# A change to a kernel

A Trainium2 kernel in Tile for eight cores. Each change is traced through the code before it is run; then its result is given, and at the end why.

## The inputs

From the reference program:

~~~python
D_MODEL = 2048
BATCH = 1
SEQ = 256
DEPTH = 1
N_META = 16
HEAD_DIM = 64
MIX_WIDTH = D_MODEL
RWKV_WIDTH = MIX_WIDTH // 2
SB_WIDTH = MIX_WIDTH - RWKV_WIDTH
RWKV_HEADS = RWKV_WIDTH // HEAD_DIM
SB_HEADS = SB_WIDTH // HEAD_DIM
DECAY_LORA = 64
ICLR_LORA = 64
GATE_LORA = 160
RWKV_COLS = 3 * RWKV_WIDTH + DECAY_LORA + ICLR_LORA + GATE_LORA
SB_COLS = 3 * SB_WIDTH
IN_COLS = RWKV_COLS + SB_COLS
D_FF = ((8 * D_MODEL // 3 + 255) // 256) * 256
CONV_WIDTH = 3
SB_BLOCK = 128
DEEPNORM_ALPHA = (2.0 * DEPTH) ** 0.25
DEEPNORM_BETA = (8.0 * DEPTH) ** -0.25
LN_EPS = 1e-5
GN_EPS = 64e-5
RMS_EPS = 1e-6
kernel_name = "hymba_rwkv7_stickbreak_deepnorm_convffn"
_first_inputs = setup_float32
_narrow_inputs = setup_float32
~~~

The reference program's inputs, by name, type and shape, before any split over the cores:

~~~text
x: bfloat16 [1, 256, 2048]
meta_tokens: bfloat16 [16, 2048]
emb_ln_g: bfloat16 [2048]
emb_ln_b: bfloat16 [2048]
w_in: bfloat16 [1, 2048, 6432]
rwkv_mu: bfloat16 [1, 3360]
rwkv_w0: bfloat16 [1, 1024]
rwkv_w2: bfloat16 [1, 64, 1024]
rwkv_a0: bfloat16 [1, 1024]
rwkv_a2: bfloat16 [1, 64, 1024]
rwkv_g2: bfloat16 [1, 160, 1024]
rwkv_k_k: bfloat16 [1, 1024]
rwkv_k_a: bfloat16 [1, 1024]
rwkv_r_k: bfloat16 [1, 16, 64]
rwkv_gn_g: bfloat16 [1, 1024]
rwkv_gn_b: bfloat16 [1, 1024]
sb_norm_g: bfloat16 [1, 1024]
w_out: bfloat16 [1, 2048, 2048]
ln1_g: bfloat16 [1, 2048]
ln1_b: bfloat16 [1, 2048]
ffn_w_up: bfloat16 [1, 2048, 11264]
ffn_conv_w: bfloat16 [1, 3, 5632]
ffn_conv_b: bfloat16 [1, 5632]
ffn_w_down: bfloat16 [1, 5632, 2048]
ln2_g: bfloat16 [1, 2048]
ln2_b: bfloat16 [1, 2048]
~~~

## The kernel

This version passes the check below. Parts that the changes do not touch are left out, as marked.

~~~python
import math
import ml_dtypes
import numpy as np
import concourse.bass as bass
import concourse.tile as tile
from concourse import mybir
AF = mybir.ActivationFunctionType
OP = mybir.AluOpType
BF = mybir.dt.bfloat16
F32 = mybir.dt.float32
GR = [list(range(8))]
T = 272
T0 = 14
N1 = T - T0
ALPHA = 2.0 ** 0.25
LAM = math.exp(-0.5)
CH = [(0, 96), (96, 192), (192, 272)]
D_FF = 5632
FF = 704
def input_shard_spec():
    A = ("core_a", "core_b", "hbm")
    return {
        "rwkv_w0": (None, A), "rwkv_a0": (None, A), "rwkv_k_k": (None, A), "rwkv_k_a": (None, A),
        "rwkv_gn_g": (None, A), "rwkv_gn_b": (None, A), "sb_norm_g": (None, A),
        "rwkv_w2": (None, None, A), "rwkv_a2": (None, None, A), "rwkv_g2": (None, None, A),
        "rwkv_r_k": (None, A, None), "w_out": (None, None, A),
        "ffn_conv_w": (None, None, A), "ffn_conv_b": (None, A), "ffn_w_down": (None, A, None),
    }
class _Consts:
    def __init__(self):
        self.cols, self.off, self.n = [], {}, 0
    def add(self, name, a):
        b = np.zeros((128, a.shape[1]), np.float32)
        b[: a.shape[0]] = a
        self.off[name] = (self.n, a.shape[1])
        self.cols.append(b)
        self.n += a.shape[1]
    def table(self):
        return np.concatenate(self.cols, axis=1)
def _consts():
# ... lines 41 to 67 left out
    return c, f
def kernel(tc, ins, outs):
    _kernel(tc, ins, outs)
def _kernel(tc, ins, outs, dbg=None):
    nc = tc.nc
    V, S, G, P = nc.vector, nc.scalar, nc.gpsimd, nc.tensor
# ... lines 74 to 77 left out
    with tc.sbuf_pool(name="sb", bufs=1) as pool, tc.psum_pool(name="ps", bufs=1) as pp, tc.manual_schedule():
        def sb(name, shape, dt=BF, tag=None, bufs=None):
            if tag is None:
                return pool.tile(shape, dt, name=name)
            return pool.tile(shape, dt, name=name, tag=tag, bufs=bufs)
        def ps(shape=(128, 512), dt=F32, tag="ps"):
            return pp.tile(list(shape), dt, name=tag, tag=tag, bufs={"ps": 4, "pz": 2, "pj": 2}[tag])
        def dump(name, ap):
            if dbg is not None and name in dbg:
                nc.sync.dma_start(out=dbg[name][:], in_=ap)
        pid = nc.sync.partition_id()
# ... lines 89 to 95 left out
        rA, rB, rC, rD = sb("rA", [32, 128]), sb("rB", [32, 128]), sb("rC", [64, 128]), sb("rD", [32, 128])
# ... lines 97 to 99 left out
        CF = sb("cf", [128, cf.n], F32)
# ... lines 101 to 105 left out
        W = {}
        Wall = sb("Wall", [128, 6, 16, 128], tag="big", bufs=1)
        CB = sb("cb", [128, cb.n])
        def loadw(n, o):
            W[n] = Wall[:, len(W)]
            nc.sync.dma_start(out=W[n], in_=w_in[:, bass.ds(pid * 128 + o, 128)].rearrange("(k p) n -> p k n", p=128))
        C = lambda n: CB[0:96 if n[0] in "ml" else 128, cb.off[n][0]: cb.off[n][0] + cb.off[n][1]]
        Cf = lambda n: CF[:, cf.off[n][0]: cf.off[n][0] + cf.off[n][1]]
        idt = sb("idt", [128, 128])
        ident = idt[:]
        G.memset(ident, 1.0)
        G.affine_select(ident, ident, [[1, 128]], OP.is_equal, 0.0, base=0, channel_multiplier=-1)
        V.memset(rB[:], 0.0)
        V.memset(rC[:], 0.0)
        V.memset(rD[:], 0.0)
        eps = sb("eps", [128, 5], F32)
        V.memset(eps[:, 0:1], 1e-5)
        V.memset(eps[:, 1:2], 64e-5)
        V.memset(eps[:, 2:3], 1e-6)
        V.memset(eps[:, 4:5], 40.0)
        V.memset(eps[:, 3:4], 8 * math.log(2.0))
        mu = ins["rwkv_mu"]
        w2a2 = sb("w2a2", [128, 128])
        G.dma_start(out=rB[0:3, :], in_=mu[0, 0:3072].rearrange("(k c) -> k c", c=1024)[:, bass.ds(pidg * 128, 128)])
        G.dma_start(out=rB[3:5, :], in_=mu[0, 3072:3328].rearrange("(k p) -> k p", p=128))
        for r, n in ((5, "rwkv_w0"), (6, "rwkv_a0"), (7, "rwkv_k_k"), (8, "rwkv_k_a")):
            G.dma_start(out=rB[r:r + 1, :], in_=ins[n][0:1, :])
        G.dma_start(out=rB[9:10, 0:32], in_=mu[0:1, 3328:3360])
        G.dma_start(out=w2a2[0:64, :], in_=ins["rwkv_w2"][0])
        G.dma_start(out=w2a2[64:128, :], in_=ins["rwkv_a2"][0])
        nc.sync.dma_start(out=CB[:], in_=tab[:, :])
        G.memset(Wall[0:1, 0, 0, 0:1], 0.0)
        loadw("k", 1024)
        loadw("r", 0)
        loadw("v", 2048)
        loadw("sq", 3360)
        loadw("sk", 4384)
        loadw("sv", 5408)
        nc.sync.dma_start(out=rD[0:1, :], in_=ins["rwkv_r_k"][0:1, :, :].rearrange("a h d -> a (h d)"))
        for r, n in ((1, "rwkv_gn_g"), (2, "rwkv_gn_b"), (3, "sb_norm_g")):
            nc.sync.dma_start(out=rD[r:r + 1, :], in_=ins[n][0:1, :])
        g2 = sb("g2", [128, 2, 128])
        nc.sync.dma_start(out=g2[:, 0, :], in_=ins["rwkv_g2"][0, 0:128, :])
        nc.sync.dma_start(out=g2[0:32, 1, :], in_=ins["rwkv_g2"][0, 128:160, :])
        wo = sb("wo", [128, 16, 256])
        nc.sync.dma_start(out=wo[:], in_=ins["w_out"][0].rearrange("(k p) n -> p k n", p=128))
        wu = sb("wu", [128, 16, 1408])
        w_up = ins["ffn_w_up"][0]
        nc.sync.dma_start(out=wu[:, :, 0:704], in_=w_up[:, bass.ds(pid * FF, FF)].rearrange("(k p) n -> p k n", p=128))
        nc.sync.dma_start(out=wu[:, :, 768:1408], in_=w_up[:, bass.ds(pid * FF + D_FF, 640)].rearrange("(k p) n -> p k n", p=128))
        nc.sync.dma_start(out=wu[:, :, 704:768], in_=w_up[:, bass.ds(pid * FF + D_FF + 640, 64)].rearrange("(k p) n -> p k n", p=128))
        nc.sync.dma_start(out=rC[0:16, :], in_=ins["ln1_g"][0, :].rearrange("(k p) -> k p", p=128))
        nc.sync.dma_start(out=rC[16:32, :], in_=ins["ln1_b"][0, :].rearrange("(k p) -> k p", p=128))
        for i in range(3):
            nc.sync.dma_start(out=rC[32 + 6 * i: 37 + 6 * i, :], in_=ins["ffn_conv_w"][0, i, 0:640].rearrange("(k p) -> k p", p=128))
            nc.sync.dma_start(out=rC[37 + 6 * i: 38 + 6 * i, 0:64], in_=ins["ffn_conv_w"][0, i:i + 1, 640:704])
        nc.sync.dma_start(out=rC[50:55, :], in_=ins["ffn_conv_b"][0, 0:640].rearrange("(k p) -> k p", p=128))
        nc.sync.dma_start(out=rC[55:56, 0:64], in_=ins["ffn_conv_b"][0:1, 640:704])
        nc.sync.dma_start(out=rC[56:58, :], in_=ins["ln1_g"][0, bass.ds(pid * 256, 256)].rearrange("(k p) -> k p", p=128))
        st = sb("st", [128, 9, 6], F32)
        mv = sb("mv", [128, 3, 2], F32)
        rstd = sb("rstd", [128, 3], F32)
        nmr = sb("nmr", [128, 3], F32)
        def rs_nm(i):
            S.activation(rstd[:, i:i + 1], mv[:, i, 1:2], AF.Ln, bias=eps[:, 0:1])
            S.activation(rstd[:, i:i + 1], rstd[:, i:i + 1], AF.Exp, scale=-0.5)
        def nrm(i, *aps):
            V.scalar_tensor_tensor(nmr[:, i:i + 1], mv[:, i, 0:1], -1.0, rstd[:, i:i + 1], OP.mult, OP.mult)
            for ap in aps:
                V.tensor_scalar(ap, ap, rstd[:, i:i + 1], nmr[:, i:i + 1], OP.mult, OP.add)
        hTf = sb("hT", [128, 16, T + 2], tag="hT", bufs=1)
        hT = hTf[:, :, 2:T + 2]
        TP = 288
        cs = sb("cs", [128, 3, 97], F32)
        sg = sb("sg", [128, TP], F32)
        km, rm = sb("km", [128, TP], F32), sb("rm", [128, TP], F32)
        rn, aa = sb("rn", [128, TP], F32, "q1", 1), sb("aa", [128, TP], F32)
        vm = sb("vm", [128, TP])
        for t_ in (sg, km, rm, rn, aa, vm):
            G.memset(t_[:, T:TP], 0.0)
        V.memset(cs[:, :, 0:1], 0.0)
        wm = ps(tag="pj")
        for i in range(12):
            P.matmul(wm[:], lhsT=ident, rhs=x0[:, 512 * (i % 4):512 * (i % 4) + 512], start=True, stop=True)
        for c in range(4):
            V.bn_stats(st[:, c, :], x0[:, 512 * c:512 * c + 512])
        V.bn_aggr(mv[:, 0, :], st[:, 0:4, :])
        rs_nm(0)
        junk = hTf[:].rearrange("p k t -> p (k t)")[:, 0:1024]
        ac = sb("ac", [128, 2], F32)
        S.activation(junk, x1[:, 1024:2048], AF.Identity, scale=1.0 / 2048, accum_out=ac[:, 0:1])
        S.activation(junk, x1[:, 1024:2048], AF.Square, scale=2048.0 ** -0.5, accum_out=ac[:, 1:2])
        for c in range(2):
            V.bn_stats(st[:, 4 + c, :], x1[:, 512 * c:512 * c + 512])
        G.memset(hTf[:, :, 0:2], 0.0)
        V.bn_aggr(mv[:, 1, :], st[:, 4:6, :])
        V.bn_stats(st[:, 8, :], xm[:])
# ... lines 203 to 206 left out
        mp = ps(tag="pj")
        P.matmul(mp[:, 0:2], lhsT=Cf("avg8"), rhs=me[:], start=True, stop=True)
        rp = ps([128, 1024], BF, "pz")
# ... lines 210 to 218 left out
        KT = ((0, 3), (3, 6), (6, 9), (9, 13), (13, 16))
        pts = []
        for i, (k0, k1) in enumerate(KT):
            pt = ps([128, 4, 256], BF, "ps" if i < 4 else "pj")
# ... lines 223 to 225 left out
        wm = ps(tag="pz")
# ... lines 227 to 241 left out
        pm = ps([128, 1024], BF, "pz")
# ... lines 243 to 260 left out
        dump("hT", hT[:])
        rp2 = ps([128, 1024], BF, "pj")
        P.transpose(rp2[:, 0:32], rB[:], ident[0:32, 0:32])
        colB = sb("colB", [128, 32], F32)
        V.tensor_copy(colB[:], rp2[:, 0:32])
# ... lines 266 to 268 left out
        V.tensor_scalar(omm[:, 6:7], colB[:, 8:9], -1.0, 1.0, OP.mult, OP.add)
        colD = sb("colD", [128, 32], F32)
        colC = sb("colC", [128, 64], F32)
        def allgather(dst, src, pat="R p f -> S p R f"):
            with tc.collective(replica_groups=GR, shared_outs=[dst], sems=1) as cc:
                (r,) = cc.sems
                inc = cc.remote_dma_broadcast_einops(dst, src, remote_sem=r, repeat=pat)
                cc.wait_inc(r, inc, acquire=[dst])
        def proj(a, w, lo, n, ks=range(16)):
            for k in ks:
                P.matmul(a[0:n, 0:T], lhsT=w[:, k, lo:lo + n], rhs=hT[:, k, :], start=k == 0, stop=k == 15)
            return a
        def mixa(t, a, i, n, eng):
            if eng == "act":
                S.activation(t[0:n, 0:T], a[0:n, 0:T], AF.Identity, scale=omm[0:n, i:i + 1])
            else:
                V.tensor_scalar(t[0:n, 0:T], a[0:n, 0:T], omm[0:n, i:i + 1], None, OP.mult)
        def mixb(t, a, i, n, o=None):
            o = t if o is None else o
            m = colB[0:n, i:i + 1] if i < 5 else colD[0:n, 4:5]
            V.scalar_tensor_tensor(o[0:n, 1:T], a[0:n, 0:T - 1], m, t[0:n, 1:T], OP.mult, OP.add)
        yrw = sb("yrw", [128, N1])
        ysb = sb("ysb", [128, N1])
        gg = sb("gg", [128, T])
        qT, kT = sb("qT", [128, T]), sb("kT", [128, T])
        vt = sb("vt", [128, 3, 128])
        VK = (0, 128, 144)
        def projs():
            for n, dst in (("sq", qT), ("sk", kT)):
                a = ps(tag="pj")
                for j in range(0, 16, 4):
                    proj(a, W[n], 0, 128, range(j, j + 4))
                    yield
                if n == "sq":
                    S.mul(dst[:], a[:, 0:T], 0.125)
                else:
                    S.copy(dst[:], a[:, 0:T])
            for i in range(3):
                a = ps(tag="pj")
                for j in range(0, 16, 8):
                    for k in range(j, j + 8):
                        P.matmul(a[:, 0:128], lhsT=hT[:, k, VK[i]:VK[i] + 128], rhs=W["sv"][:, k, :], start=k == 0, stop=k == 15)
                    yield
                S.copy(vt[:, i, :], a[:, 0:128])
            a = ps(tag="pj")
            P.matmul(a[:, 0:T], lhsT=g2[:, 0, :], rhs=LG[:, :, 0, :], start=True, stop=False)
            P.matmul(a[:, 0:T], lhsT=g2[0:32, 1, :], rhs=LG[0:32, :, 1, :], start=False, stop=True)
            yield
            S.copy(gg[:], a[:, 0:T])
            state["gg"] = True
        def attn():
            HD = (slice(0, 64), slice(64, 128))
            z, e, s0, A0 = [], [], [], []
            W1 = T + 160
            def scores(d, st):
                a = ps(tag="pz")
                P.matmul(a[:, 0:T], lhsT=kT[d, 0:128], rhs=qT[d, :], start=True, stop=False)
                P.matmul(a[:, T:T + 144], lhsT=kT[d, 128:256], rhs=qT[d, 128:T], start=False, stop=False)
                P.matmul(a[:, T + 144:W1], lhsT=kT[d, 144:272], rhs=qT[d, 256:T], start=False, stop=st)
                return a
            def mask(t):
                for o in (0, T):
                    G.affine_select(t[:, o:o + 128], t[:, o:o + 128], [[1, 128]], OP.is_gt, 0.0, base=0, channel_multiplier=-1)
                l = t[:, T + 144:W1]
                G.affine_select(l, l, [[1, 16]], OP.is_gt, 0.0, base=112, channel_multiplier=-1)
                G.affine_select(l, l, [[0, 16]], OP.is_ge, 0.0, base=-112, channel_multiplier=1)
            for h in range(2):
                z.append(scores(HD[h], True))
                e.append(sb("e%d" % h, [128, W1], F32, "fgt", 2))
                s0.append(sb("s0%d" % h, [128, W1], BF, "fsv", 2))
                A0.append(sb("a0%d" % h, [128, W1], BF, "fsl", 2))
            yield
            for h in range(2):
                S.activation(e[h][:], z[h][:, 0:W1], AF.Relu, scale=-1.0, bias=eps[:, 4:5])
                yield
                S.activation(e[h][:], e[h][:], AF.Exp, scale=-1.0, bias=eps[:, 4:5])
                yield
                S.activation(e[h][:], e[h][:], AF.Ln, bias=1.0)
                yield
            for h in range(2):
                V.tensor_tensor(s0[h][:], z[h][:, 0:W1], e[h][:], OP.max)
                yield
                mask(s0[h])
            yield
            Z = []
            for h in range(2):
                a = scores(HD[h], False)
                s1, s2 = s0[h][:, T:T + 144], s0[h][:, T + 144:W1]
                P.matmul(a[:, 0:T], lhsT=C("ntri"), rhs=s0[h][:, 0:T], start=False, stop=False)
                P.matmul(a[:, 128:T], lhsT=C("nones"), rhs=s1, start=False, stop=False)
                P.matmul(a[:, 256:T], lhsT=C("nones"), rhs=s2, start=False, stop=False)
                P.matmul(a[:, T:W1], lhsT=C("ntri"), rhs=s0[h][:, T:W1], start=False, stop=False)
                P.matmul(a[:, T + 128:T + 144], lhsT=C("nones"), rhs=s2, start=False, stop=True)
                Z.append(a)
                yield
            for h in range(2):
                S.activation(A0[h][:], Z[h][:, 0:W1], AF.Exp)
                yield
                mask(A0[h])
            yield
            po = ps(tag="pz")
            for h in range(2):
                d = HD[h]
                P.matmul(po[d, 0:T], lhsT=vt[:, 0, d], rhs=A0[h][:, 0:T], start=True, stop=False)
                P.matmul(po[d, 128:T], lhsT=vt[:, 1, d], rhs=A0[h][:, T:T + 144], start=False, stop=False)
                P.matmul(po[d, 256:T], lhsT=vt[:, 2, d], rhs=A0[h][:, T + 144:W1], start=False, stop=True)
                yield
            osq = sb("osq", [128, T])
            S.activation(osq[:], po[:, 0:T], AF.Square)
            yield
            pv = ps(tag="pj")
            P.matmul(pv[:, 0:T], lhsT=C("blk64"), rhs=osq[:], start=True, stop=True)
            yield
            ors = sb("ors", [128, T], F32)
            S.activation(ors[:], pv[:, 0:T], AF.Ln, bias=eps[:, 2:3])
            S.activation(ors[:], ors[:], AF.Exp, scale=-0.5)
            yield
            V.scalar_tensor_tensor(ysb[:], po[:, T0:T], colD[:, 3:4], ors[:, T0:T], OP.mult, OP.mult)
            dump("ysb", ysb[:])
        state = {}
        sproj, sattn = projs(), attn()
        def pump(which="ab"):
            if "a" in which:
                next(sproj, None)
            if "b" in which:
                next(sattn, None)
        l1 = sb("l1", [128, T], F32, "q2", 1)
        a1 = proj(ps(), wl, 0, 128)
        hO = sb("hO", [128, 16, 35])
        G.tensor_copy(hO[:], hTf[:, :, bass.ds(pidg * 34 + 1, 35)])
        mixa(l1, a1, 3, 128, "act")
        mixb(l1, a1, 3, 128)
        pg = ps(tag="pj")
        lo_ = sb("lo", [128, 2, 34], F32)
        lgo = sb("lgo", [128, 2, 34])
        G.memset(lgo[:, 1, :], 0.0)
        GN = ((128, 128), (256, 32))
        for j, (o, n) in enumerate(GN):
            for k in range(16):
                P.matmul(pg[0:n, 35 * j:35 * j + 35], lhsT=wl[:, k, o:o + n], rhs=hO[:, k, :], start=k == 0, stop=k == 15)
# ... lines 409 to 417 left out
        px = ps(tag="pz")
        P.matmul(px[:, 0:T], lhsT=w2a2[0:64, :], rhs=la[0:64, :], start=True, stop=True)
        S.activation(sg[:, 0:T], px[:, 0:T], AF.Sigmoid, bias=colB[:, 5:6])
        pa = ps(tag="pz")
# ... lines 422 to 429 left out
        mixa(km, ak, 1, 128, "dve")
        mixb(km, ak, 1, 128)
        ksq = sb("ksq", [128, T])
        S.activation(ksq[:], km[:, 0:T], AF.Square, scale=colB[:, 7:8])
        ar = proj(ps(), W["r"], 0, 128, range(13))
        pk = ps(tag="pz")
        P.matmul(pk[:, 0:T], lhsT=C("blk"), rhs=ksq[:], start=True, stop=True)
        proj(ar, W["r"], 0, 128, range(13, 16))
        E = sb("E", [128, 3, 97], F32)
        Ei = sb("Ei", [128, 3, 96], F32)
        S.activation(Ei[:], cs[:, :, 1:97], AF.Exp, scale=LAM)
        S.activation(E[:], cs[:], AF.Exp, scale=-LAM)
        V.tensor_scalar(rn[:, 0:T], pk[:, 0:T], 1e-24, 65536.0, OP.max, OP.mult)
        t1 = sb("t1", [128, TP], F32)
        G.tensor_scalar(t1[:], aa[:], colB[:, 8:9], omm[:, 6:7], OP.mult, OP.add)
        kp = sb("kp", [128, TP], F32)
        G.tensor_tensor(kp[:], km[:], t1[:], OP.mult)
        S.activation(rn[:, 0:T], rn[:, 0:T], AF.Ln)
        S.activation(rn[:, 0:T], rn[:, 0:T], AF.Exp, scale=-0.5, bias=eps[:, 3:4])
        mixa(rm, ar, 0, 128, "act")
        r3 = lambda ap: ap.rearrange("p (c t) -> p c t", c=3)
        G.tensor_tensor(r3(aa[:]), r3(aa[:]), Ei[:], OP.mult)
        kE, kA = sb("kE", [128, TP], F32), sb("kA", [128, TP], F32)
        KR = sb("KR", [128, 2, TP])
        BK = sb("BK", [128, 2, TP])
# ... lines 455 to 457 left out
        V.tensor_tensor(BK[:, 0, :], kA[:], rn[:], OP.mult)
        G.tensor_tensor(r3(BK[:, 1, :]), r3(kp[:]), Ei[:], OP.mult)
        LG = sb("LG", [128, 8, 2, 34])
        allgather(LG[:].rearrange("p r a t -> p r (a t)"), lgo[:].rearrange("p a t -> p (a t)"))
        av_ = proj(ps(), W["v"], 0, 128)
        vm32 = sb("vm32", [128, T], F32)
        mixa(vm32, av_, 2, 128, "act")
        rk = sb("rk", [128, T])
        rkw = sb("rkw", [128, 128])
        pump("a")
        pump("a")
        NH = 96
        CS = [(0, 96), (96, 192), (192, 288)]
        GA, XN, XT, NI, TK, RH = [], [], [], [], [], []
        for c, (a, b) in enumerate(CS):
            nx = sb("nx%d" % c, [96, 2, 2, 96])
            xt_ = sb("xt%d" % c, [96, 2, 96])
            for h in range(2):
                d = slice(64 * h, 64 * h + 64)
                pq = ps()
                P.matmul(pq[0:96, 0:96], lhsT=BK[d, 0, a:b], rhs=KR[d, 0, a:b], start=True, stop=True)
                P.matmul(pq[0:96, 96:192], lhsT=KR[d, 0, a:b], rhs=BK[d, 0, a:b], start=True, stop=True)
                V.tensor_tensor(nx[:, h].rearrange("p s t -> p (s t)"), pq[0:96, 0:192], C("m2"), OP.mult)
            nf = nx[:].rearrange("p h s t -> p (h s) t")
            if c == 0:
                V.tensor_tensor(nf, nf, C("id4")[0:96].rearrange("p (s t) -> p s t", s=4), OP.add)
            else:
                G.affine_select(nf, nf, [[0, 4], [1, 96]], OP.not_equal, 1.0, base=0, channel_multiplier=-1)
            NI.append(nx[:, :, 0, :]); XN.append(nx[:, :, 1, :]); XT.append(xt_[:])
            if c == 1:
                pd = ps([128, 1024], BF, "pz")
                P.transpose(pd[:, 0:32], rD[:], ident[0:32, 0:32])
                S.copy(colD[:], pd[:, 0:32])
            if c != 1:
                V.tensor_tensor(xt_[:], nx[:, :, 0, :], C("lv1t").unsqueeze(1).broadcast_to([96, 2, 96]), OP.mult)
            if c == 1:
                mixb(vm32, av_, 2, 128, vm)
                G.tensor_copy(vm[:, 0:1], vm32[:, 0:1])
                V.tensor_tensor(xt_[:], nx[:, :, 0, :], C("lv1t").unsqueeze(1).broadcast_to([96, 2, 96]), OP.mult)
            pump("a")
            pump("a")
        def gram2(c):
            a, b = CS[c]
            ga = sb("ga%d" % c, [96, 2, 3, 96])
            for h in range(2):
                d = slice(64 * h, 64 * h + 64)
                pq = ps()
                P.matmul(pq[0:96, 0:96], lhsT=BK[d, 0, a:b], rhs=KR[d, 1, a:b], start=True, stop=True)
                P.matmul(pq[0:96, 96:288], lhsT=BK[d, 1, a:b], rhs=KR[d, :, a:b], start=True, stop=True)
                V.tensor_tensor(ga[:, h].rearrange("p s t -> p (s t)"), pq[0:96, 0:288], C("m3"), OP.mult)
            GA.append(ga)
            pq = ps()
            for h in range(2):
                d = slice(64 * h, 64 * h + 64)
                P.matmul(pq[0:96, d], lhsT=ga[:, h, 1, :], rhs=TK[c][:, 0, d], start=True, stop=True)
            rh = sb("rh%d" % c, [96, 128])
            S.copy(rh[:], pq[0:96, 0:128])
            RH.append(rh)
        def toks(c):
            a, b = CS[c]
            pt = ps()
            nt = 4 if c else 3
            for i, (x, w) in enumerate(((vm[:], C("cen")), (BK[:, 0, :], ident), (BK[:, 1, :], ident), (KR[:, 0, :], ident))[:nt]):
                P.matmul(pt[0:96, 128 * i:128 * i + 128], lhsT=x[:, a:b], rhs=w, start=True, stop=True)
            tk = sb("tk%d" % c, [96, nt, 128])
            S.copy(tk[:].rearrange("p a b -> p (a b)"), pt[0:96, 0:128 * nt])
            TK.append(tk)
        for li, m in enumerate((2, 4, 8, 16, 32, 64)):
            PB = []
            for c in range(3):
                pq = ps()
                for h in range(2):
                    P.matmul(pq[0:96, h * 96:h * 96 + 96], lhsT=NI[c][:, h, :], rhs=XN[c][:, h, :], start=True, stop=True)
                pbt = sb("pb%d_%d" % (m, c), [96, 2, 96], BF, "pb%d" % c, 2)
                V.tensor_tensor(pbt[:], pq[0:96, 0:192].rearrange("p (h t) -> p h t", h=2), C("lv%d" % m).unsqueeze(1).broadcast_to([96, 2, 96]), OP.mult)
                PB.append(pbt)
            if li == 0:
                mixb(rm, ar, 0, 128)
                V.tensor_tensor(r3(KR[:, 1, :]), r3(rm[:]), E[:, :, 1:97], OP.mult)
                G.tensor_tensor(rk[:], rm[:, 0:T], kp[:, 0:T], OP.mult)
                G.tensor_scalar(rkw[:], C("blk"), colD[:, 0:1], None, OP.mult)
            pump("a")
            for c in range(3):
                pbt = PB[c]
                pr = ps()
                if m < 64:
                    for h in range(2):
                        P.matmul(pr[0:96, h * 192:h * 192 + 96], lhsT=XT[c][:, h, :], rhs=pbt[:, h, :], start=True, stop=True)
                        P.matmul(pr[0:96, h * 192 + 96:h * 192 + 192], lhsT=pbt[:, h, :], rhs=XT[c][:, h, :], start=True, stop=True)
                    xn_ = sb("x%d_%d" % (m, c), [96, 2, 2, 96], BF, "xl%d" % c, 2)
                    (S.copy if c != 1 else V.tensor_copy)(xn_[:].rearrange("p h z t -> p (h z t)"), pr[0:96, 0:384])
                    XN[c], XT[c] = xn_[:, :, 0, :], xn_[:, :, 1, :]
                else:
                    for h in range(2):
                        P.matmul(pr[0:96, h * 96:h * 96 + 96], lhsT=pbt[:, h, :], rhs=XT[c][:, h, :], start=True, stop=True)
                    xn_ = sb("x%d_%d" % (m, c), [96, 2, 96])
                    (S.copy if c != 1 else V.tensor_copy)(xn_[:].rearrange("p h t -> p (h t)"), pr[0:96, 0:192])
                    XT[c] = xn_[:]
            pump("b")
            if li < 3:
                toks(li)
            if 2 <= li < 5:
                gram2(li - 2)
            if li < 2:
                pump("a")
            pump("b")
            if li >= 2:
                pump("b")
        py = ps(tag="pz")
        bon = sb("bon", [128, T], F32)
        ysq = sb("ysq", [128, T])
        grs = sb("grs", [128, T], F32, "q2", 1)
        gt = sb("gt", [128, T], F32, "q3", 1)
        HS = (slice(0, 64), slice(64, 128))
        def outs_(c, u, S_):
            a, b = CS[c]
            for h, d in enumerate(HS):
                P.matmul(py[d, a:b], lhsT=TK[c][:, 0, d], rhs=GA[c][:, h, 2, :], start=True, stop=False)
                P.matmul(py[d, a:b], lhsT=u[:, d], rhs=GA[c][:, h, 0, :], start=False, stop=c == 0)
            if c:
                P.matmul(py[:, a:b], lhsT=S_[:], rhs=KR[:, 1, a:b], start=False, stop=True)
        def bonus():
            pb = ps(tag="pj")
            P.matmul(pb[:, 0:T], lhsT=rkw[:], rhs=rk[:], start=True, stop=True)
            V.tensor_tensor(bon[:], pb[:, 0:T], vm[:, 0:T], OP.mult)
            G.tensor_scalar(bon[:], bon[:], colD[:, 2:3], None, OP.add)
            G.tensor_tensor(bon[:], bon[:], gg[:], OP.mult)
        def gnorm(a, b):
            S.activation(ysq[:, a:b], py[:, a:b], AF.Square)
            V.scalar_tensor_tensor(gt[:, a:b], py[:, a:b], colD[:, 1:2], gg[:, a:b], OP.mult, OP.mult)
            yield
            pv = ps(tag="pj")
            P.matmul(pv[:, 0:b - a], lhsT=C("blk64"), rhs=ysq[:, a:b], start=True, stop=True)
            S.activation(grs[:, a:b], pv[:, 0:b - a], AF.Ln, bias=eps[:, 1:2])
            S.activation(grs[:, a:b], grs[:, a:b], AF.Exp, scale=-0.5)
            yield
            lo = max(a, T0)
            V.tensor_tensor(gt[:, lo:b], gt[:, lo:b], grs[:, lo:b], OP.mult)
            V.tensor_tensor(yrw[:, lo - T0:b - T0], gt[:, lo:b], bon[:, lo:b], OP.add)
        def wmat(c):
            pw = ps()
            for h, d in enumerate(HS):
                P.matmul(pw[d, 0:96], lhsT=TK[c][:, 3, d], rhs=XT[c][:, h, :], start=True, stop=True)
            wt = sb("wt%d" % c, [128, 96])
            S.copy(wt[:], pw[:, 0:96])
            return wt
        def upre(c):
            pu = ps()
            for h, d in enumerate(HS):
                P.matmul(pu[0:96, d], lhsT=XT[c][:, h, :], rhs=RH[c][:, d], start=h == 0, stop=c == 0 and h == 1)
            return pu
        def ufin(c, pu):
            u = sb("u%d" % c, [96, 128])
            V.tensor_scalar(u[:], pu[0:96, 0:128], -1.0, None, OP.mult)
            return u
        def spre(c, S_):
            pS = ps()
            P.matmul(pS[:, 0:128], lhsT=TK[c][:, 2, :], rhs=TK[c][:, 0, :], start=True, stop=False)
            if S_ is not None:
                P.matmul(pS[:, 0:128], lhsT=ident, rhs=S_[:], start=False, stop=False)
            return pS
        def sfin(c, pS, u):
            P.matmul(pS[:, 0:128], lhsT=TK[c][:, 1, :], rhs=u[:], start=False, stop=True)
            s2 = sb("S%d" % c, [128, 128])
            V.scalar_tensor_tensor(s2[:], pS[:, 0:128], E[:, c, 96:97], C("blk"), OP.mult, OP.mult)
            return s2
        pu0 = upre(0)
        u0 = ufin(0, pu0)
        pS0 = spre(0, None)
        w1 = wmat(1)
        pu1 = upre(1)
        S0 = sfin(0, pS0, u0)
        w2 = wmat(2)
        pump("ab")
        while "gg" not in state:
            pump("a")
        P.matmul(pu1[0:96, 0:128], lhsT=w1[:], rhs=S0[:], start=False, stop=True)
        u1 = ufin(1, pu1)
        bonus()
        pu2 = upre(2)
        pS1 = spre(1, S0)
        outs_(0, u0, None)
        pump("b")
        S1 = sfin(1, pS1, u1)
        outs_(1, u1, S0)
        gnA = gnorm(0, 192)
        next(gnA)
        P.matmul(pu2[0:96, 0:128], lhsT=w2[:], rhs=S1[:], start=False, stop=True)
        u2 = ufin(2, pu2)
        pump("b")
        next(gnA)
        outs_(2, u2, S1)
        gnB = gnorm(192, T)
        next(gnB)
        next(gnA, None)
        next(gnB)
        next(gnB, None)
        for _ in range(40):
            pump("ab")
        dump("yrw", yrw[:])
        ES = sb("ES", [128, 2, 8, N1], tag="es", bufs=1)
        esb, erw = ES[:, 0], ES[:, 1]
        NA = 192 - T0
        def gather(pairs):
            with tc.collective(replica_groups=GR, shared_outs=[d for d, _, _ in pairs], sems=len(pairs)) as cc:
                incs = [cc.remote_dma_broadcast_einops(d, x, remote_sem=r, repeat=pat) for r, (d, x, pat) in zip(cc.sems, pairs)]
                for r, i, (d, _, _) in zip(cc.sems, incs, pairs):
                    cc.wait_inc(r, i, acquire=[d])
        PAT = "R p f -> S p R f"
        gather([(esb, ysb[:], PAT), (erw[:, :, 0:NA], yrw[:, 0:NA], PAT), (erw[:, :, NA:N1], yrw[:, NA:N1], PAT)])
        pc_ = ps([128, 1024], BF, "pj")
        P.transpose(pc_[:, 0:64], rC[:], ident[0:64, 0:64])
        V.tensor_copy(colC[:], pc_[:, 0:64])
        U = sb("U", [128, 8, 2, N1 + 2], tag="wl", bufs=1)
        G.tensor_copy(U[:, :, :, N1:N1 + 1], colC[:, 0:16].rearrange("p (r m) -> p r m", m=2).unsqueeze(3))
        G.tensor_copy(U[:, :, :, N1 + 1:N1 + 2], colC[:, 16:32].rearrange("p (r m) -> p r m", m=2).unsqueeze(3))
        ub, uq, ug = sb("ub", [128, 2, N1]), sb("uq", [128, 2, N1]), sb("ug", [128, 2, N1])
        hown = sb("hown", [128, 2, N1])
        V.tensor_copy(hown[:], hTf[:, bass.ds(pidv * 2, 2), T0 + 2:T + 2])
        onesb = sb("onesb", [128, 128])
        V.memset(onesb[:], 1.0)
        wm = ps(tag="pj")
        for i in range(9):
            P.matmul(wm[:], lhsT=ident, rhs=hTf[:].rearrange("p k t -> p (k t)")[:, 0:512], start=True, stop=True)
        wa = [ps(), ps()]
        for m in range(2):
            for k in range(8, 16):
                P.matmul(wa[m][:, 0:N1], lhsT=wo[:, k, 128 * m:128 * m + 128], rhs=esb[:, k - 8, :], start=k == 8, stop=False)
        for m in range(2):
            for k in range(8):
                P.matmul(wa[m][:, 0:NA], lhsT=wo[:, k, 128 * m:128 * m + 128], rhs=erw[:, k, 0:NA], start=False, stop=False)
        for m in range(2):
            for k in range(8):
# ... lines 691 to 694 left out
        strow = sb("strow", [1, 2, 2 * N1])
        for i, t in enumerate((ub, uq)):
            a = ps()
            for m in range(2):
                P.matmul(a[0:1, 0:N1], lhsT=onesb[:, 0:1], rhs=t[:, m, :], start=m == 0, stop=m == 1)
            S.copy(strow[:, 0, i * N1:(i + 1) * N1], a[0:1, 0:N1])
            V.tensor_tensor(strow[:, 1, i * N1:(i + 1) * N1], a[0:1, 0:N1], strow[:, 0, i * N1:(i + 1) * N1], OP.subtract)
        S8 = sb("S8", [8, 4 * N1])
        gather([(U[:, :, 0, 0:N1], ug[:, 0, :], PAT), (U[:, :, 1, 0:N1], ug[:, 1, :], PAT), (S8[:], strow[:].rearrange("p a f -> p (a f)"), "R p f -> S (R p) f")])
        wd = sb("wd", [128, 6, 2048], tag="big", bufs=1)
        G.memset(wd[0:1, 0, 0:1], 0.0)
        nc.sync.dma_start(out=wd[:, 0:5, :], in_=ins["ffn_w_down"][0, 0:640, :].rearrange("(k p) n -> p k n", p=128))
        nc.sync.dma_start(out=wd[0:64, 5, :], in_=ins["ffn_w_down"][0, 640:704, :])
        bc = {}
        for n in ("ln1_g", "ln1_b", "ln2_g", "ln2_b"):
            bc[n] = sb("bc_" + n, [128, 512])
            for g in range(4):
                nc.sync.dma_start(out=bc[n][32 * g:32 * g + 32, :], in_=ins[n][0:1, 512 * g:512 * g + 512].broadcast_to([32, 512]))
        S8v = S8[:].rearrange("p (a i f) -> p a i f", a=2, i=2)
        mean, rs1, mr1 = sb("mean", [128, T], F32, "q5", 1)[:, 0:N1], sb("rs1", [128, T], F32, "q6", 1)[:, 0:N1], sb("mr1", [128, T], F32, "q7", 1)[:, 0:N1]
        def stats1():
            p1, p2 = ps(tag="pj"), ps(tag="pj")
            for i, p_ in enumerate((p1, p2)):
                for z in range(2):
                    P.matmul(p_[:, 0:N1], lhsT=onesb[0:8, :], rhs=S8v[:, z, i, :], start=z == 0, stop=z == 1)
            S.mul(mean[:], p1[:, 0:N1], 1.0 / 2048)
            S.activation(mr1[:], mean[:], AF.Square)
            V.scalar_tensor_tensor(rs1[:], p2[:, 0:N1], 1.0 / 2048, mr1[:], OP.mult, OP.subtract)
# ... lines 723 to 730 left out
        def own():
            G.tensor_copy(uo[:], U[:].rearrange("p r m f -> p (r m) f")[:, :, bass.ds(pidg * 32 + 2, 32)])
            for g in range(4):
                G.tensor_copy(ro[:, 0, g, :], rs1[0:1, bass.ds(pidg * 32 + 2, 32)])
                G.tensor_copy(ro[:, 1, g, :], mr1[0:1, bass.ds(pidg * 32 + 2, 32)])
        def residual():
            pr = ps(tag="pz")
# ... lines 738 to 742 left out
            pr = ps(tag="pz")
# ... lines 744 to 759 left out
        def up(lo):
            a = ps(tag=rot.pop(0))
            for k in list(range(0, 16, 2)) + list(range(1, 16, 2)):
                P.matmul(a[:, 0:N1 + 2], lhsT=wu[:, k, lo:lo + 128], rhs=Uk[:, k, :], start=k == 0, stop=k == 15)
            return a
        TS = (5, 0, 1, 2, 3, 4)
# ... lines 766 to 769 left out
        def finish(t, n, vt_, sl_, pv_, vo):
            V.scalar_tensor_tensor(act[0:n, t, :], vt_, pv_[vo, N1 + 1:N1 + 2], sl_, OP.subtract, OP.mult)
# ... lines 772 to 805 left out
        PA = sb("PA", [128, 4, 2, 512], tag="hT", bufs=1)
        RE = sb("RE", [128, 4, 2, 512], tag="es", bufs=1)
        KD = (5, 0, 1, 2, 3, 4)
        dn = {}
        def down(j, t, ks):
            if (j, t) not in dn:
                dn[j, t] = ps()
            for k in ks:
                n = 64 if k == 5 else 128
                P.matmul(dn[j, t][:], lhsT=av[0:n, k, t], rhs=wv[0:n, k, j], start=k == 5, stop=k == 4)
        def fold(j):
            rd = ps(tag="pz")
            for g in range(4):
                for t in range(2):
                    P.matmul(rd[32 * g:32 * g + 32, 0:128], lhsT=sel[:, t, :], rhs=RE[:, j, t, 128 * g:128 * g + 128], start=t == 0, stop=t == 1)
            V.tensor_tensor(ss[:, 128 * j:128 * j + 128], rd[:, 0:128], res[:, 128 * j:128 * j + 128], OP.add)
            V.bn_stats(st2[:, j, :], ss[:, 128 * j:128 * j + 128])
# ... lines 823 to 832 left out
            incs = [cc.remote_dma_broadcast_einops(RE[:, j], PA[:, j], remote_sem=cc.sems[j], rearrange="R (S i) t c -> S (R i) t c", sizes={"S": 8, "i": 16}) for j in range(4)]
# ... lines 834 to 849 left out
        FIN = sb("fin", [128, 2, 8, 256], tag="xf", bufs=1)
# ... lines 851 to 865 left out
~~~

## The check

Each version is built for the chip and then run in the instruction-level simulator with its race detector on. The run must end, and the outputs must be finite and agree with the reference within bounds. A version can fail by a data race, a semaphore race, a deadlock, NaN or inf, wrong values, a read of memory that it has not written, or a refusal by the build. The simulator fills memory that was never written with NaN and refuses most reads of bytes that still belong to an earlier tile. Tile gives a tile its slot at its first write; tiles of one tag take their slots in the order in which the code first writes them, while other ready work may be reordered; a deadlock over slots is found when the kernel is built. The race detector takes semaphore waits and drains, with what follows from them, as order. Queue order serves between TensorE's matmuls and transposes, except in the row-tile case below; on another engine it does not order a compute instruction's write after an earlier compute instruction's read, whatever the distance. It also counts as data races, when nothing orders them, two engines on one PSUM bank and 32-partition quadrant, reads included; two matmuls from different row tiles of one tiling mode into one bank and quadrant; and two Pool instructions in which different Q7 cores both read or both write the same 16 partitions, the cores being counted from each operand's start partition. A wait on an engine's compute instruction covers its earlier compute instructions. Most reads of SBUF or PSUM bytes last written under another tensor's name are refused, padding included.

## Change 1, to the kernel above

~~~diff
--- before.py
+++ after.py
@@ -149,11 +149,6 @@
         nc.sync.dma_start(out=g2[0:32, 1, :], in_=ins["rwkv_g2"][0, 128:160, :])
         wo = sb("wo", [128, 16, 256])
         nc.sync.dma_start(out=wo[:], in_=ins["w_out"][0].rearrange("(k p) n -> p k n", p=128))
-        wu = sb("wu", [128, 16, 1408])
-        w_up = ins["ffn_w_up"][0]
-        nc.sync.dma_start(out=wu[:, :, 0:704], in_=w_up[:, bass.ds(pid * FF, FF)].rearrange("(k p) n -> p k n", p=128))
-        nc.sync.dma_start(out=wu[:, :, 768:1408], in_=w_up[:, bass.ds(pid * FF + D_FF, 640)].rearrange("(k p) n -> p k n", p=128))
-        nc.sync.dma_start(out=wu[:, :, 704:768], in_=w_up[:, bass.ds(pid * FF + D_FF + 640, 64)].rearrange("(k p) n -> p k n", p=128))
         nc.sync.dma_start(out=rC[0:16, :], in_=ins["ln1_g"][0, :].rearrange("(k p) -> k p", p=128))
         nc.sync.dma_start(out=rC[16:32, :], in_=ins["ln1_b"][0, :].rearrange("(k p) -> k p", p=128))
         for i in range(3):
@@ -162,6 +157,11 @@
         nc.sync.dma_start(out=rC[50:55, :], in_=ins["ffn_conv_b"][0, 0:640].rearrange("(k p) -> k p", p=128))
         nc.sync.dma_start(out=rC[55:56, 0:64], in_=ins["ffn_conv_b"][0:1, 640:704])
         nc.sync.dma_start(out=rC[56:58, :], in_=ins["ln1_g"][0, bass.ds(pid * 256, 256)].rearrange("(k p) -> k p", p=128))
+        wu = sb("wu", [128, 16, 1408])
+        w_up = ins["ffn_w_up"][0]
+        nc.sync.dma_start(out=wu[:, :, 0:704], in_=w_up[:, bass.ds(pid * FF, FF)].rearrange("(k p) n -> p k n", p=128))
+        nc.sync.dma_start(out=wu[:, :, 768:1408], in_=w_up[:, bass.ds(pid * FF + D_FF, 640)].rearrange("(k p) n -> p k n", p=128))
+        nc.sync.dma_start(out=wu[:, :, 704:768], in_=w_up[:, bass.ds(pid * FF + D_FF + 640, 64)].rearrange("(k p) n -> p k n", p=128))
         st = sb("st", [128, 9, 6], F32)
         mv = sb("mv", [128, 3, 2], F32)
         rstd = sb("rstd", [128, 3], F32)
@@ -298,22 +298,20 @@
                 a = ps(tag="pj")
                 for j in range(0, 16, 4):
                     proj(a, W[n], 0, 128, range(j, j + 4))
+                    if j == 12:
+                        S.mul(dst[:], a[:, 0:T], 0.125) if n == "sq" else S.copy(dst[:], a[:, 0:T])
                     yield
-                if n == "sq":
-                    S.mul(dst[:], a[:, 0:T], 0.125)
-                else:
-                    S.copy(dst[:], a[:, 0:T])
             for i in range(3):
                 a = ps(tag="pj")
                 for j in range(0, 16, 8):
                     for k in range(j, j + 8):
                         P.matmul(a[:, 0:128], lhsT=hT[:, k, VK[i]:VK[i] + 128], rhs=W["sv"][:, k, :], start=k == 0, stop=k == 15)
+                    if j:
+                        S.copy(vt[:, i, :], a[:, 0:128])
                     yield
-                S.copy(vt[:, i, :], a[:, 0:128])
             a = ps(tag="pj")
             P.matmul(a[:, 0:T], lhsT=g2[:, 0, :], rhs=LG[:, :, 0, :], start=True, stop=False)
             P.matmul(a[:, 0:T], lhsT=g2[0:32, 1, :], rhs=LG[0:32, :, 1, :], start=False, stop=True)
-            yield
             S.copy(gg[:], a[:, 0:T])
             state["gg"] = True
         def attn():
@@ -338,17 +336,26 @@
                 s0.append(sb("s0%d" % h, [128, W1], BF, "fsv", 2))
                 A0.append(sb("a0%d" % h, [128, W1], BF, "fsl", 2))
             yield
-            for h in range(2):
+            def relu(h):
                 S.activation(e[h][:], z[h][:, 0:W1], AF.Relu, scale=-1.0, bias=eps[:, 4:5])
-                yield
-                S.activation(e[h][:], e[h][:], AF.Exp, scale=-1.0, bias=eps[:, 4:5])
-                yield
-                S.activation(e[h][:], e[h][:], AF.Ln, bias=1.0)
-                yield
-            for h in range(2):
+            def smax(h):
                 V.tensor_tensor(s0[h][:], z[h][:, 0:W1], e[h][:], OP.max)
-                yield
                 mask(s0[h])
+            relu(0)
+            yield
+            S.activation(e[0][:], e[0][:], AF.Exp, scale=-1.0, bias=eps[:, 4:5])
+            yield
+            S.activation(e[0][:], e[0][:], AF.Ln, bias=1.0)
+            yield
+            relu(1)
+            yield
+            S.activation(e[1][:], e[1][:], AF.Exp, scale=-1.0, bias=eps[:, 4:5])
+            yield
+            smax(0)
+            yield
+            S.activation(e[1][:], e[1][:], AF.Ln, bias=1.0)
+            yield
+            smax(1)
             yield
             Z = []
             for h in range(2):
@@ -361,11 +368,9 @@
                 P.matmul(a[:, T + 128:T + 144], lhsT=C("nones"), rhs=s2, start=False, stop=True)
                 Z.append(a)
                 yield
-            for h in range(2):
                 S.activation(A0[h][:], Z[h][:, 0:W1], AF.Exp)
+                mask(A0[h])
                 yield
-                mask(A0[h])
-            yield
             po = ps(tag="pz")
             for h in range(2):
                 d = HD[h]
@@ -464,38 +469,51 @@
         mixa(vm32, av_, 2, 128, "act")
         rk = sb("rk", [128, T])
         rkw = sb("rkw", [128, 128])
-        pump("a")
-        pump("a")
         NH = 96
         CS = [(0, 96), (96, 192), (192, 288)]
         GA, XN, XT, NI, TK, RH = [], [], [], [], [], []
-        for c, (a, b) in enumerate(CS):
-            nx = sb("nx%d" % c, [96, 2, 2, 96])
-            xt_ = sb("xt%d" % c, [96, 2, 96])
+        NX, XT0, PQ = [], [], []
+        def g1mm(c, tag):
+            a, b = CS[c]
+            NX.append(sb("nx%d" % c, [96, 2, 2, 96]))
+            XT0.append(sb("xt%d" % c, [96, 2, 96]))
+            PQ.append([])
             for h in range(2):
                 d = slice(64 * h, 64 * h + 64)
-                pq = ps()
+                pq = ps(tag=tag)
                 P.matmul(pq[0:96, 0:96], lhsT=BK[d, 0, a:b], rhs=KR[d, 0, a:b], start=True, stop=True)
                 P.matmul(pq[0:96, 96:192], lhsT=KR[d, 0, a:b], rhs=BK[d, 0, a:b], start=True, stop=True)
-                V.tensor_tensor(nx[:, h].rearrange("p s t -> p (s t)"), pq[0:96, 0:192], C("m2"), OP.mult)
+                PQ[c].append(pq)
+        def g1mask(c):
+            nx = NX[c]
+            for h in range(2):
+                V.tensor_tensor(nx[:, h].rearrange("p s t -> p (s t)"), PQ[c][h][0:96, 0:192], C("m2"), OP.mult)
             nf = nx[:].rearrange("p h s t -> p (h s) t")
             if c == 0:
                 V.tensor_tensor(nf, nf, C("id4")[0:96].rearrange("p (s t) -> p s t", s=4), OP.add)
             else:
                 G.affine_select(nf, nf, [[0, 4], [1, 96]], OP.not_equal, 1.0, base=0, channel_multiplier=-1)
-            NI.append(nx[:, :, 0, :]); XN.append(nx[:, :, 1, :]); XT.append(xt_[:])
-            if c == 1:
-                pd = ps([128, 1024], BF, "pz")
-                P.transpose(pd[:, 0:32], rD[:], ident[0:32, 0:32])
-                S.copy(colD[:], pd[:, 0:32])
-            if c != 1:
-                V.tensor_tensor(xt_[:], nx[:, :, 0, :], C("lv1t").unsqueeze(1).broadcast_to([96, 2, 96]), OP.mult)
-            if c == 1:
-                mixb(vm32, av_, 2, 128, vm)
-                G.tensor_copy(vm[:, 0:1], vm32[:, 0:1])
-                V.tensor_tensor(xt_[:], nx[:, :, 0, :], C("lv1t").unsqueeze(1).broadcast_to([96, 2, 96]), OP.mult)
+            NI.append(nx[:, :, 0, :]); XN.append(nx[:, :, 1, :]); XT.append(XT0[c][:])
+        def g1xt(c):
+            V.tensor_tensor(XT0[c][:], NX[c][:, :, 0, :], C("lv1t").unsqueeze(1).broadcast_to([96, 2, 96]), OP.mult)
+        g1mm(0, "pz")
+        g1mm(1, "ps")
+        g1mask(0)
+        for i in range(4):
             pump("a")
-            pump("a")
+        g1xt(0)
+        g1mask(1)
+        mixb(rm, ar, 0, 128)
+        mixb(vm32, av_, 2, 128, vm)
+        G.tensor_copy(vm[:, 0:1], vm32[:, 0:1])
+        g1mm(2, "ps")
+        g1mask(2)
+        pd = ps([128, 1024], BF, "pz")
+        P.transpose(pd[:, 0:32], rD[:], ident[0:32, 0:32])
+        S.copy(colD[:], pd[:, 0:32])
+        pump("a")
+        pump("a")
+        g1xt(1)
         def gram2(c):
             a, b = CS[c]
             ga = sb("ga%d" % c, [96, 2, 3, 96])
@@ -506,10 +524,11 @@
                 P.matmul(pq[0:96, 96:288], lhsT=BK[d, 1, a:b], rhs=KR[d, :, a:b], start=True, stop=True)
                 V.tensor_tensor(ga[:, h].rearrange("p s t -> p (s t)"), pq[0:96, 0:288], C("m3"), OP.mult)
             GA.append(ga)
+        def rhv(c):
             pq = ps()
             for h in range(2):
                 d = slice(64 * h, 64 * h + 64)
-                P.matmul(pq[0:96, d], lhsT=ga[:, h, 1, :], rhs=TK[c][:, 0, d], start=True, stop=True)
+                P.matmul(pq[0:96, d], lhsT=GA[c][:, h, 1, :], rhs=TK[c][:, 0, d], start=True, stop=True)
             rh = sb("rh%d" % c, [96, 128])
             S.copy(rh[:], pq[0:96, 0:128])
             RH.append(rh)
@@ -531,21 +550,31 @@
                 pbt = sb("pb%d_%d" % (m, c), [96, 2, 96], BF, "pb%d" % c, 2)
                 V.tensor_tensor(pbt[:], pq[0:96, 0:192].rearrange("p (h t) -> p h t", h=2), C("lv%d" % m).unsqueeze(1).broadcast_to([96, 2, 96]), OP.mult)
                 PB.append(pbt)
+                if li == 0 and c == 1:
+                    g1xt(2)
             if li == 0:
-                mixb(rm, ar, 0, 128)
                 V.tensor_tensor(r3(KR[:, 1, :]), r3(rm[:]), E[:, :, 1:97], OP.mult)
                 G.tensor_tensor(rk[:], rm[:, 0:T], kp[:, 0:T], OP.mult)
                 G.tensor_scalar(rkw[:], C("blk"), colD[:, 0:1], None, OP.mult)
             pump("a")
+            if li == 0:
+                pump("a")
+            if li >= 1 and li != 4:
+                pump("b")
+            if li >= 3:
+                pump("b")
+            if li >= 3:
+                rhv(li - 3)
             for c in range(3):
                 pbt = PB[c]
                 pr = ps()
+                ev = V.tensor_copy if c == 1 and li < 2 else S.copy
                 if m < 64:
                     for h in range(2):
                         P.matmul(pr[0:96, h * 192:h * 192 + 96], lhsT=XT[c][:, h, :], rhs=pbt[:, h, :], start=True, stop=True)
                         P.matmul(pr[0:96, h * 192 + 96:h * 192 + 192], lhsT=pbt[:, h, :], rhs=XT[c][:, h, :], start=True, stop=True)
                     xn_ = sb("x%d_%d" % (m, c), [96, 2, 2, 96], BF, "xl%d" % c, 2)
-                    (S.copy if c != 1 else V.tensor_copy)(xn_[:].rearrange("p h z t -> p (h z t)"), pr[0:96, 0:384])
+                    ev(xn_[:].rearrange("p h z t -> p (h z t)"), pr[0:96, 0:384])
                     XN[c], XT[c] = xn_[:, :, 0, :], xn_[:, :, 1, :]
                 else:
                     for h in range(2):
@@ -553,16 +582,11 @@
                     xn_ = sb("x%d_%d" % (m, c), [96, 2, 96])
                     (S.copy if c != 1 else V.tensor_copy)(xn_[:].rearrange("p h t -> p (h t)"), pr[0:96, 0:192])
                     XT[c] = xn_[:]
-            pump("b")
             if li < 3:
                 toks(li)
             if 2 <= li < 5:
                 gram2(li - 2)
-            if li < 2:
-                pump("a")
             pump("b")
-            if li >= 2:
-                pump("b")
         py = ps(tag="pz")
         bon = sb("bon", [128, T], F32)
         ysq = sb("ysq", [128, T])
@@ -628,24 +652,27 @@
         pu1 = upre(1)
         S0 = sfin(0, pS0, u0)
         w2 = wmat(2)
-        pump("ab")
-        while "gg" not in state:
-            pump("a")
+        pump("a")
+        pump("a")
+        pump("b")
         P.matmul(pu1[0:96, 0:128], lhsT=w1[:], rhs=S0[:], start=False, stop=True)
         u1 = ufin(1, pu1)
         bonus()
         pu2 = upre(2)
         pS1 = spre(1, S0)
+        pump("b")
         outs_(0, u0, None)
+        S1 = sfin(1, pS1, u1)
         pump("b")
-        S1 = sfin(1, pS1, u1)
         outs_(1, u1, S0)
         gnA = gnorm(0, 192)
         next(gnA)
+        pump("b")
         P.matmul(pu2[0:96, 0:128], lhsT=w2[:], rhs=S1[:], start=False, stop=True)
         u2 = ufin(2, pu2)
         pump("b")
         next(gnA)
+        pump("b")
         outs_(2, u2, S1)
         gnB = gnorm(192, T)
         next(gnB)
@@ -654,6 +681,9 @@
         next(gnB, None)
         for _ in range(40):
             pump("ab")
+        wm = ps(tag="pj")
+        for i in range(9):
+            P.matmul(wm[:], lhsT=ident, rhs=hTf[:].rearrange("p k t -> p (k t)")[:, 0:512], start=True, stop=True)
         dump("yrw", yrw[:])
         ES = sb("ES", [128, 2, 8, N1], tag="es", bufs=1)
         esb, erw = ES[:, 0], ES[:, 1]
@@ -676,9 +706,6 @@
         V.tensor_copy(hown[:], hTf[:, bass.ds(pidv * 2, 2), T0 + 2:T + 2])
         onesb = sb("onesb", [128, 128])
         V.memset(onesb[:], 1.0)
-        wm = ps(tag="pj")
-        for i in range(9):
-            P.matmul(wm[:], lhsT=ident, rhs=hTf[:].rearrange("p k t -> p (k t)")[:, 0:512], start=True, stop=True)
         wa = [ps(), ps()]
         for m in range(2):
             for k in range(8, 16):
~~~

### Trace

1. Hunks, in order.
- The `wu` tile and its three DMAs on `nc.sync` move behind the `rC` loads.
- `projs`: evacuations of `qT`, `kT` and `vt` move before their yields. The yield before the `gg` copy goes.
- `attn`: the two heads are staggered through `relu`, `smax`, Exp and Ln. Z matmuls and Exp are now paired per head (`Z`, `A0`, tag `pz`).
- The first Gram block becomes `g1mm`, `g1mask`, `g1xt`. Chunk 0 uses `pz`, chunks 1 and 2 use `ps`. `mixb(rm...)`, `mixb(vm32...)` and `pd` are re-placed.
- `gram2` splits off `rhv`. The ladder gets new pumps and `ev`.
- The tail gets new pumps, loses the `while "gg" not in state` guard and swaps `outs_(0...)` against one pump. The `wm` warm-up moves before the gather.

2. `wu`. Its shape and the three column ranges 0:704, 768:1408 and 704:768 are unchanged, covering 1408 columns. The first printed user is `up`, far later. The `rC` rows still follow `V.memset(rC[:], 0.0)`. The move only changes issue order between DMAs to different tiles.

3. Does `gg` exist before `bonus()` without the guard? Yields in `projs`: sq 4, sk 4, sv 3 x 2 = 6, so 14; the 15th `next` writes `gg` and ends. Printed "a" pumps: `for i in range(4)` gives 1-4, the two after `pd` give 5-6, li=0 gives 7-8, li=1..5 give 9-13. Then `pump("a")` twice gives 14 and 15. The 15th runs both LG matmuls and `S.copy(gg[:], a[:, 0:T])`, and `bonus()` comes after. The count is exact with nothing to spare. The old code makes 2+6+6+2 = 16 pumps in front of its tail, and its generator needs 16, so no hidden pump is implied. `LG` is bound and gathered ahead of the Gram block, so call 15 finds it.

4. Are `qT` and `kT` written before `attn` starts? sq ends in call 4 with `j == 12` and `S.mul(dst[:], a[:, 0:T], 0.125)`. sk ends in call 8, the second pump of li=0. The first "b" pump is the one at the end of li=0, so `scores` follows both in code order, and Tile derives the waits.

5. The "b" calls. `attn` now goes: 1 scores; 2 relu0; 3 Exp0; 4 Ln0; 5 relu1; 6 Exp1; 7 smax0; 8 Ln1; 9 smax1; 10 Z0; 11 A0[0]; 12 Z1; 13 A0[1]; 14 po h0; 15 po h1; 16 osq; 17 pv; 18 ors; 19 ysb. Pumps: li=0 one, li=1 two (3), li=2 two (5), li=3 three (8), li=4 two (10), li=5 three (13). The tail gives 14 after "a" 15, 15 after `spre(1, S0)`, 16 after `sfin(1...)`, 17 after the first `next(gnA)`, 18 after `ufin(2...)`, 19 before `outs_(2...)`. Call 14 reads `vt`; its third block is written in "a" call 14, which precedes it. `smax(0)` follows Ln0 and `smax(1)` follows Ln1. Each Z reads only its own `s0[h]`, already masked.

6. `pz`, two slots, in first-write order: `pk`, PQ[0][0], PQ[0][1], `pd`, z0, z1, Z0, Z1, po, py. `pk` is last read by `V.tensor_scalar(rn...)` before `g1mm(0, "pz")`. `g1mask(0)` reads both PQ[0] tiles before `pd`. `S.copy(colD...)` frees `pd` before z. Call 7 is the last reader of z0 and call 9 of z1, both ahead of Z0. Exp in 11 and 13 frees Z0 and Z1. po takes one slot at call 14; `py` is declared earlier but first written in `outs_(0...)`, and takes the other. No further `pz` first write is printed before po's last read at call 19. Does any request wait on a later reader? None in this list does, so no cycle forms.

7. `ps`, four slots. Before the Gram block `ar` and `av_` are still live; `a1` and `ak` have had their last `mixb`. `g1mm(1, "ps")` takes two slots. `g1mask(1)`, `mixb(rm, ar...)` and `mixb(vm32, av_...)` all come before `g1mm(2, "ps")`, so even if slots were handed out in strict rotation, its two would be free. In the ladder each `pq` and `pr` has its reader right behind. `rhv` adds one tile, freed by `S.copy(rh[:]...)`. In the tail pu0, pS0, pu1 and the `pw` tiles keep their order.

8. `pj`, two slots: the `projs` tile is the only one open during the ladder. Afterwards the order is gg, `pb`, attn `pv` (17, read at 18), gnA's `pv` (second `next(gnA)`, after 18), gnB's, `wm`, `pc_`. Each has its reader before the request after next.

9. Operand order in the Gram split. `g1mask` appends to NI, XN and XT in order 0, 1, 2. `XT` takes the access pattern early, but bytes are read only in the second inner loop of li=0. `g1xt(0)` and `g1xt(1)` run before the ladder; `g1xt(2)` runs at `li == 0 and c == 1`, ahead of that loop. `NX[c]` gets its unit diagonal inside `g1mask`, before any `g1xt`. `toks(0)` reads `vm` after both its writers. `colD` is written before `rkw` reads it. `rm` is complete before `KR[:, 1, :]` at li=0, and its padding T:TP was zeroed by `G.memset`.

10. `rhv`. At li=3, 4, 5 it takes c=0, 1, 2. `GA[c]` is appended at li=2, 3, 4 and `TK[c]` at li=0, 1, 2, so neither index runs out. `RH` is filled in order before `upre(0)`.

11. PSUM conflicts. Head 0 and head 1 in `g1mm` use different row tiles but separate tiles, hence separate banks; across a reuse, a VectorE or ScalarE read lies between, with Tile's waits. Two `start=True` matmuls in one PQ tile are each closed by `stop=True`; the Trainium skill says `first_mm` clears bits and not data, so the first product survives. `py` keeps its order: chunk c is complete in each half before the next chunk's start clears the bits. Its ScalarE and VectorE readers share one tensor's bank, which Tile serializes.

12. Engine legality and the moved `wm`. `ev` is a ScalarE or VectorE copy out of PSUM into SBUF; both engines may read PSUM. GpSimd touches only SBUF in `mask` and in the `affine_select` on `nx`. `wm` reads `hTf` columns 0:512 flattened, including the two zeroed columns; all are written before the projections. Its result is unread, as intended for a warm-up. `pc_` follows in `pj`: if it met the same slot, K=64 and K=128 are different tiling modes and TensorE writes in issue order. `PA`, which takes the `hT` slot, is much later.

13. Pool neighbours. `mask(A0[h])` and `G.tensor_copy(vm[:, 0:1]...)` have every operand starting at partition 0, so each core stays on its own 16 partitions. The in-place pairs depend through tiles and get waits from Tile.

14. Weighing. No printed line breaks an order, slot or operand rule. Lines 409 to 417, 422 to 429 and 455 to 457 are left out; nothing here rests on them beyond the pump count matched in step 3. The riskiest new access is the read of `gg` in `bonus()` without the guard, closed by the second `pump("a")` after `w2 = wmat(2)`. Next is `py` taking its `pz` slot beside po, closed by the Exp reads of Z0 and Z1 at calls 11 and 13. The forecast is a pass.

Verdict before the run: it passes the check (chance of passing: 88 in 100).

### Result

The version passed the check.

## Why change 1 passed

A near version deadlocked:

~~~text
concourse.bass_interp.DeadlockException: Deadlock detected!
Tile pj_1062 (needed by I-1063, InstMatmult from kernel.py::617) is waiting for a slot of tag 'pj' (without tag= or offset=, a tile's tag is its name) of pool 'ps' (bufs=2); all of that tag's slots are held by pj_1051, pj_999.
If the tiles on a line above must be live at the same time, raise bufs= for their tag or give some of them another tag.
Core 0, ins I-1064, InstActivation from kernel.py::618 deadlocked waiting for instruction I-1063, InstMatmult from kernel.py::617 to complete in instruction I-1064
[cut]
~~~

From that version to this one:

~~~diff
--- before.py
+++ after.py
@@ -299,9 +299,7 @@
                 for j in range(0, 16, 4):
                     proj(a, W[n], 0, 128, range(j, j + 4))
+                    if j == 12:
+                        S.mul(dst[:], a[:, 0:T], 0.125) if n == "sq" else S.copy(dst[:], a[:, 0:T])
                     yield
-                if n == "sq":
-                    S.mul(dst[:], a[:, 0:T], 0.125)
-                else:
-                    S.copy(dst[:], a[:, 0:T])
             for i in range(3):
                 a = ps(tag="pj")
@@ -309,10 +307,10 @@
                     for k in range(j, j + 8):
                         P.matmul(a[:, 0:128], lhsT=hT[:, k, VK[i]:VK[i] + 128], rhs=W["sv"][:, k, :], start=k == 0, stop=k == 15)
+                    if j:
+                        S.copy(vt[:, i, :], a[:, 0:128])
                     yield
-                S.copy(vt[:, i, :], a[:, 0:128])
             a = ps(tag="pj")
             P.matmul(a[:, 0:T], lhsT=g2[:, 0, :], rhs=LG[:, :, 0, :], start=True, stop=False)
             P.matmul(a[:, 0:T], lhsT=g2[0:32, 1, :], rhs=LG[0:32, :, 1, :], start=False, stop=True)
-            yield
             S.copy(gg[:], a[:, 0:T])
             state["gg"] = True
@@ -372,5 +370,4 @@
                 yield
                 S.activation(A0[h][:], Z[h][:, 0:W1], AF.Exp)
-                yield
                 mask(A0[h])
                 yield
~~~

The tightest place is tag `pj`, with two slots, around `gnorm`. The version holds because two tiles are drained in time.

- In `projs`, `S.copy(gg[:], a[:, 0:T])` now shares the fifteenth "a" call with its matmuls. That call is the second `pump("a")` after `w2 = wmat(2)`.
- In `attn`, Exp and `mask(A0[h])` now share a call. `pv` is therefore written in "b" call 17 and read in call 18, before gnA's `pv`.

The near version had one more yield before the `gg` copy, and one more per head. Fifteen "a" calls then left the `gg` tile open, and "b" call 19 only wrote the attention `pv`. Their readers came in `for _ in range(40)`, behind gnB's `pv`.

If tiles and instructions share one id count, which is inferred, counting back from I-1063 makes pj_1062 gnB's `pv`, pj_1051 the attention `pv` and pj_999 the `gg` tile. I-1064 is then the Ln in `gnorm`. Both held tiles waited for readers that the code wrote later. The check's text says that tiles of one tag are first written in code order. Both readers are ScalarE instructions that the code puts behind I-1064, and the message shows I-1064 waiting for I-1063. The message names the two holders.

On a chip. No chip run of this version is shown, and a pass in the simulator leaves that open.

The trace in hindsight. The forecast was right. Step 3 decided it with the exact count of fifteen "a" calls for `gg`. Steps 5 and 8 closed the other half by placing the attention `pv` in call 17 and its reader in call 18.

Step 8 is false in "Each has its reader": `wm` has none. Step 12 is loose in "including the two zeroed columns": the flattened 0:512 covers row 0 whole (274 columns) and part of row 1, so it takes in the two zeroed columns of both rows, four in all. Step 9's "before any `g1xt`" holds only chunk by chunk: `g1xt(0)` stands before `g1mask(1)`.

The `ps` rotation in step 7 and the tiling-mode remark in step 12 are conditional; the pass shows no fault there, but not which slots were taken.

To carry over. When generators are pumped by hand, recount the calls after every moved yield. Under `manual_schedule`, as here, check at the first write of each tile of a two-slot tag that the two slots are not both held by earlier tiles whose last accesses the code writes later.
